# A change to a kernel

A Trainium2 kernel in raw Bass. Each change is traced through the code before it is run; then its result is given, and at the end why.

## The inputs

From the reference program:

~~~python
D_MODEL = 1024
BATCH = 1
SEQ = 1024
DEPTH = 1
DEC_BATCH = 8
DEC_SEQ = 1
PAST_LEN = 1024
PAGE_SIZE = 128
DIL_GROUPS = ((128, 1), (512, 4), (2048, 16))
N_GROUPS = len(DIL_GROUPS)
HEADS_PER_GROUP = 4
ATT_HEADS = N_GROUPS * HEADS_PER_GROUP
ATT_HEAD_DIM = 64
ATT_WIDTH = ATT_HEADS * ATT_HEAD_DIM
ATT_OUT_WIDTH = HEADS_PER_GROUP * ATT_HEAD_DIM
ALIBI_EXP = 8.0
DN_HEADS = 4
DN_HEAD_DIM = 128
DN_WIDTH = DN_HEADS * DN_HEAD_DIM
DN_CONV = 4
DN_CHUNK = 64
DT_MIN = 1e-3
DT_MAX = 1e-1
D_FF = 2816
FFN_CONV = 3
DEEPNORM_ALPHA = (2 * DEPTH) ** 0.25
DEEPNORM_BETA = (8 * DEPTH) ** -0.25
LN_EPS = 1e-5
RMS_EPS = 1e-6
OFF_DN_QKV = 3 * ATT_WIDTH
OFF_DN_Z = OFF_DN_QKV + 3 * DN_WIDTH
OFF_DN_BETA = OFF_DN_Z + DN_WIDTH
OFF_DN_A = OFF_DN_BETA + DN_HEADS
OFF_GATE = OFF_DN_A + DN_HEADS
IN_WIDTH = OFF_GATE + 2 * D_MODEL
kernel_name = 'hybrid_dilated_attn_gated_deltanet_convffn_deepnorm_step'
~~~

The reference program's inputs, by name, type and shape:

~~~text
x_prompt: float32 [1, 1024, 1024]
x_sample: float32 [8, 1, 1024]
cache_kv_w128: float32 [1, 8, 128, 2, 4, 64]
cache_kv_w512: float32 [1, 8, 512, 2, 4, 64]
cache_kv_w2048: float32 [1, 8, 1024, 2, 4, 64]
state_dn_conv: float32 [1, 8, 3, 1536]
state_dn_S: float32 [1, 8, 4, 128, 128]
state_ffn_conv: float32 [1, 8, 2, 2816]
w_in: float32 [1, 1024, 6408]
w_dn_conv: float32 [1, 4, 1536]
dn_a_log: float32 [1, 4]
dn_dt_bias: float32 [1, 4]
dn_onorm_w: float32 [1, 128]
w_att_out: float32 [1, 256, 1024]
w_dn_out: float32 [1, 512, 1024]
w_o: float32 [1, 1024, 1024]
ln1_g: float32 [1, 1024]
ln1_b: float32 [1, 1024]
w_up: float32 [1, 1024, 5632]
w_ffn_conv: float32 [1, 3, 2816]
b_ffn_conv: float32 [1, 2816]
w_down: float32 [1, 2816, 1024]
ln2_g: float32 [1, 1024]
ln2_b: float32 [1, 1024]
~~~

## The kernel

This version passes the check below. Parts that the changes do not touch are left out, as marked.

~~~python
import numpy as np
import concourse.bass as bass
from concourse import mybir
from contextlib import ExitStack
F32 = mybir.dt.float32
F32R = mybir.dt.float32r
ALU = mybir.AluOpType
ACT = mybir.ActivationFunctionType
AX = mybir.AxisListType
P = 128
D_MODEL, SEQ, SAMPLES = 1024, 1024, 8
D_FF = 2816
# ... lines 13 to 35 left out
TILES = SEQ // P
# ... lines 37 to 64 left out
def build(nc, I, O):
    ctx = ExitStack()
    with ctx:
        def sem(name):
            return ctx.enter_context(nc.semaphore(name))
# ... lines 70 to 110 left out
        with middle:
# ... lines 112 to 135 left out
            dqk = held(middle, "dqk", [P, 2, 8, P])
# ... lines 137 to 143 left out
            with part:
# ... lines 145 to 149 left out
                us, XT, S = (held(part, n, [P, 4 * P]) for n in ("us", "XT", "S"))
# ... lines 151 to 185 left out
        B34 = ctx.enter_context(nc.psum_tensor("B34", [P, 2, 512], F32))
# ... lines 187 to 206 left out
        kv_stored = sem("kv_stored")
        conv_step, conv_tanh, conv_out, conv_stored, tail_stored = (
            sem("conv_step"), sem("conv_tanh"), sem("conv_out"), sem("conv_stored"), sem("tail_stored"))
        small_step = sem("small_step")
        sample_rows = sem("sample_rows")
        samp_in, samp_pe, samp_act, samp_dve = sem("samp_in"), sem("samp_pe"), sem("samp_act"), sem("samp_dve")
        dcst_in, dn_in, z_in, att_in = sem("dcst_in"), sem("dn_in"), sem("z_in"), sem("att_in")
        used = sem("used")
        gates_in = [sem("gates_in0"), sem("gates_in1")]
        merged, m_high, m_low, acc_in = sem("merged"), sem("m_high"), sem("m_low"), sem("acc_in")
        ln_sq, ln_sum, ln_stat, ln_var, ln_root, ln_mean, ln_wide, ln_cent, ln_aff, h_high, h_low, ln_step = (
            sem(n) for n in ("ln_sq", "ln_sum", "ln_stat", "ln_var", "ln_root", "ln_mean", "ln_wide", "ln_cent", "ln_aff",
                             "h_high", "h_low", "ln_step"))
        fstate_in, f_zero, a_taken, f_step, f_gelu, f_prod, f_high, f_low = (
            sem(n) for n in ("fstate_in", "f_zero", "a_taken", "f_step", "f_gelu", "f_prod", "f_high", "f_low"))
        y_stored, ftail_stored = sem("y_stored"), sem("ftail_stored")
        last_in = [sem(f"last_in{n}") for n in range(3)]
        ds_in, ds_pe, ds_act, ds_dve, ds_scaled, ds_prod, ds_new, ds_o = (
            sem(n) for n in ("ds_in", "ds_pe", "ds_act", "ds_dve", "ds_scaled", "ds_prod", "ds_new", "ds_o"))
        half_set = sem("half_set")
        values_in = sem("values_in")
        ss_ready, rs_ready = sem("ss_ready"), sem("rs_ready")
        cf_pe, cf_dve, cf_act = sem("cf_pe"), sem("cf_dve"), sem("cf_act")
        g_turned, g_stored, g_in = sem("g_turned"), sem("g_stored"), sem("g_in")
        decay_sum, decay_exp, decay_weighted = sem("decay_sum"), sem("decay_exp"), sem("decay_weighted")
        front_done = sem("front_done")
        squared, k_summed, k_rooted = sem("squared"), sem("k_summed"), sem("k_rooted")
        kd_ready, vp_ready, at_ready = sem("kd_ready"), sem("vp_ready"), sem("at_ready")
        rows_turned, kq_in, v_in = sem("rows_turned"), sem("kq_in"), sem("v_in")
        turned_stored = [sem("turned_stored0"), sem("turned_stored1")]
# ... lines 237 to 244 stand in the diff
            sem("of_high"), sem("of_low"))
        ae_ready, ae_exp, ao_ready, ao_done, ao_high, ao_low = (
            sem("ae_ready"), sem("ae_exp"), sem("ao_ready"), sem("ao_done"), sem("ao_high"), sem("ao_low"))
        gate_stored, dn_step, shifted, state_stored = (
            [sem("gate_stored0"), sem("gate_stored1")], sem("dn_step"), sem("shifted"), sem("state_stored"))
        GT = (0, 12, 6)
        S_FILLS = (5, 3, 21, 33, 4)
        ALL_QKV = 3 * U_DN
        def pairs(eng, first, count):
            with eng.Fori(0, count // 2) as i:
                for half in (0, 1):
                    yield i * 2 + (first + half), half, i
        def peeled(first, count):
            for n in range(first, first + count):
                yield n, n % 2, None
        def after(eng, s, n):
            if not (isinstance(n, int) and n <= 0):
                eng.wait_ge(s, n)
        def bulk(eng):
            yield from peeled(0, 2)
            yield from pairs(eng, 2, U_BLK - 2)
        class Steps:
            def __init__(self, eng, s):
                self.eng, self.s, self.base, self.n = eng, s, 0, 0
            def item(self, index, per):
                self.base, self.n, self.per = index * per, 0, per
            def link(self, ins):
                self.n += 1
                ins.then_inc(self.s, 1)
                self.eng.wait_ge(self.s, self.base + self.n)
# ... lines 275 to 301 left out
            return t.rearrange("p j (d i) -> p j d i", d=2) if g == 2 else t
        def stored_before(b, par, g, n):
            if g == 0:
                return (b - par) * 8
            if g == 1:
                return n[0] * 16 + 64
            return (n - par) * 16 + 128
        LO, HI = slice(0, HB), slice(HB, P)
        QUARTER = [slice(n * QB, (n + 1) * QB) for n in range(4)]
        def quarter_blocks(which=range(4)):
            for h in range(DN_H):
                for n in which:
                    yield h, n, QUARTER[n], slice(h * QB, (h + 1) * QB)
        QUARTERS = 18
        LEVELS = 6
        class Beside:
            def __init__(self, u, par, units, quarter, start_unit):
                self.u, self.par, self.units, self.quarter, self.start_unit, self.c = (
                    u, par, units, quarter, start_unit, 0)
            def run(self, n):
                end = min(self.c + n, QUARTERS * self.units)
                for c in range(self.c, end):
                    x, q = c // QUARTERS, c % QUARTERS
                    if q == 0:
                        self.start_unit(self.u + x, (self.par + x) % 2)
                    self.quarter(self.u + x, (self.par + x) % 2, q // 6, q % 6)
                self.c = end
            def rest(self):
                self.run(QUARTERS * self.units)
        def tiles():
            u = U_GATE + EARLY
# ... lines 333 to 339 stand in the diff
                    yield f, j, 2 * f + j
            for f in range(KT):
                yield f, 2, 2 * KT + f
        MIX_SLICE = 3 * U_MIX
        MIX_USED = 3 * (U_MIX - U_BRANCH)
        MIX_PAIRS = {17: ((0, 0), (0, 1)), 18: ((0, 2),), 19: ((0, 3),), 20: ((1, 0),), 21: ((1, 1),), 22: ((1, 2),)}
        MIX_AFFINE = {19: ((0, 0), (0, 1)), 20: ((0, 2), (0, 3)), 21: ((1, 0),), 22: ((1, 1),), 23: ((1, 2),)}
        def mix_weights(f):
            if f < 2:
                return wh[:, f, :], wl[:, f, :]
            c = slice(f % 2 * KT * P, (f % 2 + 1) * KT * P)
            return tuple(h[:, f // 2 - 1].rearrange("p k t -> p (k t)")[:, c] for h in (hh, hl))
        def last_slices():
            for j in range(THIRDS):
                for f in range(KT):
                    yield j, f, j * KT + f
        LAST_PAIRS = {13: ((0, 0),), 14: ((0, 1),), 16: ((0, 2), (0, 3)), 19: ((1, 0),), 20: ((1, 1),), 21: ((1, 2),)}
        LAST_AFFINE = {14: ((0, 0),), 15: ((0, 1),), 17: ((0, 2), (0, 3)), 20: ((1, 0),), 21: ((1, 1),), 22: ((1, 2),)}
        LN_CENTRED = (PAIRS, THIRDS * PAIRS + PAIRS)
        LAST_SUMS = {5: (0, 1), 6: (2, 3), 7: (4, 5), 8: (6, 7), 15: (14, 15), 16: (), 22: (21, 22), 23: (23,)}
        SUMMED = {}
        for s in range(5, 3 * KT):
            for n in LAST_SUMS.get(s, (s - 1,)):
                SUMMED[n] = s
        def two(q):
            return slice(2 * q, 2 * q + 2)
        def ffn_tiles(eng, f0, n):
            if f0 == 0:
                yield from peeled(0, 2)
                yield from pairs(eng, 2, n - 2)
            else:
# ... lines 371 to 382 left out
        def _(sp):
# ... lines 384 to 417 left out
            for b, par, g, n, prev, kind in blocks_of(sp, next_bias):
# ... lines 419 to 438 left out
                elif g == 1:
# ... lines 440 to 462 left out
            def qk_rows(t):
                sp.dma_start(dqk[:, t % 2], dn_scr[0:8, :, t * P:(t + 1) * P].rearrange("f p t -> p f t")).then_inc(
# ... lines 465 to 468 left out
                sp.dma_start(dv[:], tok_scr[8:12, t * P:(t + 1) * P, :].rearrange("f t e -> t f e")).then_inc(v_in, 16)
            def decays(t):
                sp.dma_start(ET[:].rearrange("p h q -> p (h q)"), g_scr[t:t + 1, :].to_broadcast([P, DN_H * P])).then_inc(
                    g_in, 16)
            load(U_GATE + 2, 0)
            for n in range(2):
                cached(n, vals, values_in)
            sp.wait_ge(g_turned, 1)
            sp.dma_start(g_scr.rearrange("t (h q) -> (t h) q", h=DN_H), gT[:]).then_inc(g_stored, 16)
            for n in range(2, SK // 4):
                cached(n, vals, values_in)
            sp.wait_ge(g_stored, 16)
            decays(0)
            kq_turned(0)
            qk_rows(0)
            v_turned(0)
            for x in range(EARLY - 1):
                load(U_GATE + 3 + x, (x + 1) % 2)
                gate_out(U_GATE + x, x % 2)
            gate_out(U_GATE + EARLY - 1, (EARLY - 1) % 2)
            for i, u, units in tiles():
                load(u + 2, u % 2)
                if i < TILES:
                    if i > 0:
                        sp.wait_ge(ao_low, i + 1)
                    sp.dma_start(abuf[:].rearrange("p g h c -> p g (h c)"),
                                 att_scr[:, i * P:(i + 1) * P, :].rearrange("g t c -> t g c")).then_inc(att_in, 16)
                if i > 0:
                    after(sp, of_ready, i - 1)
                    sp.dma_start(zin[:], dn_scr[12:16, :, (i - 1) * P:i * P].rearrange("f p t -> p f t")).then_inc(z_in, 16)
# ... lines 499 to 505 stand in the diff
                for x in range(1, units):
                    gate_out(u + x - 1, (u + x - 1) % 2)
                    load(u + x + 2, (u + x) % 2)
                if i + 1 < TILES:
                    sp.wait_ge(vp_ready, i + 1)
                    v_turned(i + 1)
                gate_out(u + units - 1, (u + units - 1) % 2)
            sp.wait_ge(s_ready, TILES + 1)
            sp.dma_start(O["pS"], S[:]).then_inc(state_stored, 16)
            def gates_of(f, par):
                sp.dma_start(gates[:, par, :, :], gate_scr[bass.ds(f * 2, 2)].rearrange("g p t -> p g t")).then_inc(
                    gates_in[par], 16)
            sp.wait_ge(of_low, TILES)
            sp.wait_ge(state_stored, 16)
            sp.dma_start(sin[:], dn_scr[:, :, SEQ:TOK].rearrange("f p b -> p f b")).then_inc(ds_in, 16)
            for h in range(DN_H):
                sp.dma_start(sS[:, h], I["sS"][:, h]).then_inc(state_in[h], 16)
            for par in (0, 1):
                sp.wait_ge(gate_stored[par], 16 * 2)
            gates_of(0, 0)
            gates_of(1, 1)
            for u in range(U_BRANCH - BESIDE_SAMPLES, U_BRANCH):
                load(u + 2, u % 2)
                if u + 1 < U_BRANCH:
                    gate_out(u, u % 2)
            for h in range(DN_H):
                sp.wait_ge(ds_new, 2 * h + 2)
                sp.dma_start(O["sS"][:, h], sS[:, h]).then_inc(state_stored, 16)
            gate_out(U_BRANCH - 1, (U_BRANCH - 1) % 2)
            for par in (0, 1):
# ... lines 536 to 651 left out
        def _(pe):
# ... lines 653 to 662 left out
            def slice_start(u, par, j, n=KT):
                after(pe, taken, u * 3 + (j - 2))
# ... lines 665 to 707 left out
            for b, par, g, n, prev, kind in blocks_of(pe):
# ... lines 709 to 712 left out
                after(pe, biased, b)
# ... lines 714 to 722 left out
                after(pe, v_taken, b)
                after(pe, o_taken, b)
# ... lines 725 to 730 left out
                after(pe, pt_taken, b)
# ... lines 732 to 771 left out
            beside.run(S_FILLS[0])
# ... lines 773 to 777 left out
            beside.run(S_FILLS[1])
# ... lines 779 to 785 left out
            beside.run(S_FILLS[2])
# ... lines 787 to 790 left out
                                   start=True, stop=True)
            step(ins)
            pe.wait_ge(samp_dve, 2)
            step(nc.tensor.matmul(B34[0:SAMPLES, 0, 0:4], sm[0:4, 4:6, :].rearrange("p a c -> p (a c)"),
                                  ident[0:4, 0:4], start=True, stop=True))
            pe.wait_ge(samp_dve, 3)
            step(nc.tensor.matmul(B56[:, 0, 0:4], cst[0:SAMPLES, C_R:C_FOLD], sm[0:SAMPLES, 6, :],
                                  start=True, stop=True))
            beside.run(S_FILLS[3])
            pe.wait_ge(samp_dve, 4)
            pe.wait_ge(samp_in, 16 * 7)
            for n in range(3):
                nc.tensor.matmul(B7[0:SAMPLES, 0:256], rt[:], og[:, n, :], start=n == 0, stop=False)
            for n in range(3):
                nc.tensor.matmul(B7[0:SAMPLES, 0:256], ident[0:SAMPLES, 0:SAMPLES], self_p[:, n, :], start=False,
                                 stop=n == 2)
            nc.tensor.matmul(B7[0:SAMPLES, 256:260], rt[:], sm[:, 7, :], start=True, stop=False)
            for n in range(3):
                ins = nc.tensor.matmul(B7[0:SAMPLES, 256:260], ident[0:SAMPLES, 0:SAMPLES], self_s[:, n, :],
                                       start=False, stop=n == 2)
            step(ins)
            beside.run(S_FILLS[4])
            pe.wait_ge(samp_dve, 5)
            for n in range(2):
                ins = nc.tensor.matmul(B34[:, 1, n * SAMPLES:(n + 1) * SAMPLES], o8[:, n * P:(n + 1) * P],
                                       ident[0:SAMPLES, 0:SAMPLES], start=True, stop=True)
            step(ins)
            beside.rest()
            heads = [(h, slice(h * P, (h + 1) * P)) for h in range(DN_H)]
            def turned(t):
                pe.wait_ge(on_ready, t + 1)
# ... lines 822 to 828 stand in the diff
                else:
# ... lines 830 to 839 stand in the diff
                pe.wait_ge(xt_diag, (t + 1) * 2)
                for h, c in heads:
                    ins = nc.tensor.matmul(B34[:, 0, c], XT[:, c], us[:, c], start=True, stop=True)
                ins.then_inc(u_done, 1)
# ... lines 844 to 852 stand in the diff
            for i, u, units in tiles():
                beside = Beside(u, u % 2, units, quarter, start_unit)
                f_turn, f_keys, f_mask, f_x, f_level, f_scan = FILLS[units]
                after(pe, xt_ready, i * (LEVELS + 1))
# ... lines 857 to 867 stand in the diff
                beside.run(f_keys)
                pe.wait_ge(dn_in, 16 * i + 16)
                after(pe, o_ready, i - 1)
                pe.wait_ge(ao_low, i + 1)
                for h, c in heads:
                    nc.tensor.matmul(B34[:, 0, c], dqk[:, i % 2, 4 + h, :], dqk[:, i % 2, 4 + h, :], start=True, stop=True)
                    ins = nc.tensor.matmul(B34[:, 1, c], dqk[:, i % 2, 4 + h, :], dqk[:, i % 2, h, :], start=True,
                                           stop=True)
                ins.then_inc(front_done, 1)
                beside.run(f_mask)
                beside.run(f_x)
                for lv in range(LEVELS):
                    if lv == 0:
                        pe.wait_ge(x_turned, i + 1)
                        pe.wait_ge(lb_ready, i + 1)
                    else:
                        pe.wait_ge(x_added, i * (LEVELS - 1) + lv)
                    if lv < LEVELS - 2:
                        for h, n, r, c in quarter_blocks():
                            ins = nc.tensor.matmul(B56[r, 1, c], Lb[(lv + 1) % 2][r, h, :], X[r, h, :], start=True,
                                                   stop=True)
                    elif lv == LEVELS - 2:
                        for h, n, r, c in quarter_blocks((0, 2)):
                            ins = nc.tensor.matmul(B56[QUARTER[n + 1], 1, c], Lo32[r, h, :], X[r, h, :], start=True,
                                                   stop=True)
                    else:
                        pe.wait_ge(xt_diag, i * 2 + 1)
                        for h in range(DN_H):
# ... lines 896 to 905 stand in the diff
                        pe.wait_ge(s_ready, i + 1)
                        for n in range(2):
# ... lines 908 to 915 stand in the diff
                        after(pe, of_ready, i - 1)
                    if lv < LEVELS - 2:
                        for h, n, r, c in quarter_blocks():
                            ins = nc.tensor.matmul(B7[r, c], Y[r, h, :], XTq[r, h, :], start=True, stop=True)
                    elif lv == LEVELS - 2:
                        for h, n, r, c in quarter_blocks((1,)):
                            ins = nc.tensor.matmul(B56[r, 0, c], XTq[r, h, :], Y[r, h, :], start=True, stop=True)
                        ins.then_inc(z_done, 1)
                        for h, n, r, c in quarter_blocks((1, 3)):
                            ins = nc.tensor.matmul(B7[QUARTER[n - 1], c], Y[r, h, :], XTq[r, h, :], start=True, stop=True)
                    else:
                        for h in range(DN_H):
# ... lines 928 to 933 stand in the diff
            pe.wait_ge(of_low, TILES)
            pe.wait_ge(ds_dve, 1)
            nc.tensor.matmul(B34[:, 0, 0:64], dcst[0:SAMPLES, D_ONE:D_ONE + P],
                             sdiag[:].rearrange("s x b h -> s (x b h)"), start=True, stop=True).then_inc(ds_pe, 1)
            beside.run(3)
            pe.wait_ge(ds_act, 2)
            one = dcst[:, D_ONE:D_ONE + 1]
            nc.tensor.matmul(B34[0:64, 1, 0:1], s64[:, 0, :], one, start=True, stop=True).then_inc(ds_pe, 1)
            beside.run(3)
            pe.wait_ge(rs_ready, 1)
            nc.tensor.matmul(B34[:, 1, 64:128], s64[0:64, 1, 0:1].to_broadcast([64, P]), ident[0:64, 0:64], start=True,
                             stop=True).then_inc(ds_pe, 1)
            beside.run(5)
            pe.wait_ge(ds_dve, 2)
            def sample_out(n):
                h, b0 = n // 2, n % 2 * 4
                pe.wait_ge(ds_new, n + 1)
                for i in range(4):
                    col = h * SAMPLES + b0 + i
                    ins = nc.tensor.matmul(B7[:, col:col + 1], sS[:, h, b0 + i, :], s64[:, 2, col:col + 1], start=True,
                                           stop=True)
                return ins
            for n in range(8):
                h, b0 = n // 2, n % 2 * 4
                pe.wait_ge(ds_scaled, n + 1)
                bank = B56[:, n % 2, :]
                nc.tensor.matmul(bank, dcst[:, D_ONE:D_ONE + P], sdv[:, n % 2].rearrange("p i k -> p (i k)"),
                                 start=True, stop=False)
                for i in range(4):
                    col = h * SAMPLES + b0 + i
                    ins = nc.tensor.matmul(bank[:, i * P:(i + 1) * P], s64[:, 4, col:col + 1].to_broadcast([P, P]),
# ... lines 965 to 968 left out
            beside.run(2)
            sample_out(7).then_inc(ds_o, 1)
            beside.run(2)
            pe.wait_ge(ds_act, 3)
            nc.tensor.matmul(B34[0:32, 1, 0:1], s64[:, 0, 0:32], one, start=True, stop=True).then_inc(ds_pe, 1)
            beside.run(3)
# ... lines 975 to 1109 left out
            for j, f, s in last_slices():
                after(pe, used, before + s - 2)
# ... lines 1112 to 1127 left out
        def _(act):
# ... lines 1129 to 1132 left out
            def high(u, par):
                act.wait_ge(w_in[par], (u - par) * 8 + 16)
                after(act, slice_done, u * 3 - 3)
# ... lines 1136 to 1161 left out
            for b, par, g, n, prev, kind in blocks_of(act):
# ... lines 1163 to 1165 left out
                def take_part(j):
# ... lines 1167 to 1169 left out
                    if j == 0:
                        act.wait_ge(conv_out, b - BLOCKS)
                        if kind == "dn" or isinstance(b, int) and b < 2 * BLOCKS + 6:
                            after(act, turned_stored[par], (b - (BLOCKS + par)) * 32)
# ... lines 1174 to 1176 left out
                after(act, pv_done, b)
                nc.scalar.activation(vtok[:, par, :], B7[:, 0:256], ACT.Copy).then_inc(v_taken, 1)
                act.wait_ge(maxed, b + 1)
                after(act, pt_done, b)
                after(act, o_stored[par], stored_before(b, par, g, n))
# ... lines 1182 to 1188 left out
                after(act, pv_done, b)
# ... lines 1190 to 1196 left out
                if kind != "att":
                    f = b - BLOCKS
                    after(act, conv_stored, f * 16)
# ... lines 1200 to 1202 left out
                elif kind == "z":
# ... lines 1204 to 1211 left out
            def quarter(u, par, j, c):
                if c == 5:
                    act.wait_ge(slice_done, u * 3 + (j + 1))
                    if j == 0:
                        after(act, gate_stored[par], (u - (U_GATE + par)) * 8)
# ... lines 1217 to 1227 left out
            beside.run(S_FILLS[0])
# ... lines 1229 to 1231 left out
            beside.run(S_FILLS[1])
            act.wait_ge(cf_pe, 1)
            nc.scalar.activation(gT[:], B56[0:DN_H * TILES, 0, 0:P], ACT.Copy).then_inc(g_turned, 1)
            nc.scalar.activation(cf[:, 1, 0:32], B7[:, 0:32], ACT.Exp)
            nc.scalar.activation(cf[:, 2, 0:32], B7[:, 32:64], ACT.Exp).then_inc(cf_act, 1)
            act.wait_ge(cf_dve, 1)
            nc.scalar.activation(cf[:, 3, 0:32], cf[:, 3, 0:32], ACT.Exp).then_inc(cf_act, 1)
            nc.scalar.activation(onh[:], cst[:, C_ON:C_ON + 1], ACT.Copy, scale=0.5).then_inc(cf_act, 1)
            beside.run(S_FILLS[2])
            act.wait_ge(samp_pe, 5)
            act.wait_ge(samp_dve, 3)
            act.wait_ge(small_step, SMALL_S)
            nc.scalar.activation(ssc[:], ssc[:], ACT.Exp)
            nc.scalar.activation(self_s[:], self_s[:], ACT.Exp).then_inc(samp_act, 1)
            def decay_of(t):
                act.wait_ge(decay_sum, t + 1)
                for h in range(DN_H):
                    ins = nc.scalar.activation(ET[:, h, :], ET[:, h, :], ACT.Exp,
                                               bias=cf[:, 4, t * DN_H + h:t * DN_H + h + 1])
                ins.then_inc(decay_exp, 1)
            def squares(t):
                act.wait_ge(kq_in, 16 * t + 16)
                nc.scalar.activation(sqk[:], qkt[:, 4:8, :], ACT.Square, scale=0.5).then_inc(squared, 1)
                nc.scalar.activation(qkt[:, 0:4, :], qkt[:, 0:4, :], ACT.Square, scale=0.5).then_inc(squared, 1)
            beside.run(S_FILLS[3])
            act.wait_ge(cf_dve, 2)
            decay_of(0)
            beside.run(S_FILLS[4])
            act.wait_ge(samp_pe, 7)
            osp = B34[:, 1, 0:2 * SAMPLES].rearrange("p (n b) -> p n b", n=2)
            nc.scalar.activation(oh[:, 0:2, SEQ:TOK], osp, ACT.Copy).then_inc(ao_high, 1)
            act.wait_ge(samp_dve, 5)
# ... lines 1264 to 1270 stand in the diff
                                               scale=cf[:, 1, t * DN_H + h:t * DN_H + h + 1])
                ins.then_inc(qs_taken, 1)
            def update_of(t):
                act.wait_ge(u_done, t + 1)
                nc.scalar.activation(us[:], B34[:, 0, :], ACT.Copy, scale=-1.0).then_inc(u_taken, 1)
            def key_sides(t):
                act.wait_ge(decay_weighted, t + 1)
                for h in range(DN_H):
                    ins = nc.scalar.activation(kd[:, t % 2, h, :], qkt[:, 4 + h, :], ACT.Identity, bias=0.0,
                                               scale=rn[:, 11, h:h + 1])
                ins.then_inc(kd_ready, 1)
            def value_sides(t):
                act.wait_ge(k_rooted, t + 1)
                act.wait_ge(v_in, 16 * t + 16)
                for h in range(DN_H):
                    ins = nc.scalar.activation(vp[:, t % 2, h, :], dv[:, h, :], ACT.Identity, bias=0.0,
                                               scale=rn[:, 2, h:h + 1])
                ins.then_inc(vp_ready, 1)
            def out_squares(t):
                act.wait_ge(o_ready, t + 1)
                nc.scalar.activation(sqq[:], of[:], ACT.Square).then_inc(o_squared, 1)
            def out_high(t):
                act.wait_ge(of_ready, t + 1)
                nc.scalar.activation(oh[:, 2:6, t * P:(t + 1) * P], of[:], ACT.Copy).then_inc(of_high, 1)
            def start_unless_last(last):
                def start(u, par):
                    if u != last:
                        start_unit(u, par)
                return start
            for i, u, units in tiles():
                last = u + units - 1
                beside = Beside(u, u % 2, units, quarter, start_unless_last(last if i < TILES else None))
                f_turn, f_keys, f_mask, f_x, f_level, f_scan = FILLS[units]
                if i == TILES:
                    out_high(TILES - 2)
                    decayed_out(TILES - 1)
                    beside.run(5)
                    update_of(TILES - 1)
                    beside.run(3)
                    out_squares(TILES - 1)
                    beside.rest()
                    out_high(TILES - 1)
                    break
                if i > 1:
                    out_high(i - 2)
                beside.run(f_keys)
                beside.run(f_mask)
                beside.run(f_x)
                for lv in range(LEVELS):
                    act.wait_ge(y_done, i * LEVELS + (lv + 1))
                    if lv < LEVELS - 1:
                        nc.scalar.activation(Y[:], four(B56[:, 1, 0:4 * QB]), ACT.Copy).then_inc(y_taken, 1)
                    else:
                        nc.scalar.activation(Yw[HI], four(B56[HI, 1, 0:4 * HB]), ACT.Copy).then_inc(y_taken, 1)
                    if lv == LEVELS - 2:
                        act.wait_ge(x_added, i * (LEVELS - 1) + lv)
                        act.wait_ge(xt_ready, i * (LEVELS + 1) + (lv + 1))
                        after(act, u_done, i)
                        for n in range(2):
                            nc.scalar.activation(Xw[QUARTER[n], :, n * QB:(n + 1) * QB], X[QUARTER[n]], ACT.Copy)
                        for n in (2, 3):
                            ins = nc.scalar.activation(XTf[QUARTER[n], :, n * QB:(n + 1) * QB], XTq[QUARTER[n]], ACT.Copy)
                        ins.then_inc(xt_diag, 1)
# ... lines 1334 to 1355 stand in the diff
                nc.scalar.activation(oh[:, 0:2, i * P:(i + 1) * P], B34[:, 0, 0:256].rearrange(
                    "p (n k) -> p n k", n=2), ACT.Copy).then_inc(ao_high, 1)
                if i + 1 < TILES:
                    squares(i + 1)
                beside.rest()
            beside = Beside(U_BRANCH - BESIDE_SAMPLES, (U_BRANCH - BESIDE_SAMPLES) % 2, BESIDE_SAMPLES, quarter, start_unit)
            beside.run(12)
            nc.scalar.activation(babuf[0:SAMPLES, 6, TILES, :], babuf[0:SAMPLES, 1, TILES, :], ACT.Exp).then_inc(
                ds_act, 1)
            beside.run(3)
            act.wait_ge(ds_in, 16)
            nc.scalar.activation(s64[:, 0, :], sin[:, 0:8, :].rearrange("p h b -> p (h b)"), ACT.Square,
                                 scale=0.5).then_inc(ds_act, 1)
            beside.run(10)
            act.wait_ge(ds_o, 1)
            nc.scalar.activation(s64[:, 0, 0:32], B7[:, 0:32], ACT.Square).then_inc(ds_act, 1)
            beside.rest()
            act.wait_ge(of_ready, TILES + 1)
            nc.scalar.activation(oh[:, 2:6, SEQ:TOK], sof[:], ACT.Copy).then_inc(of_high, 1)
            def merge_high(f):
                for j in range(THIRDS):
                    act.wait_ge(merged, f * 3 + (j + 1))
                    nc.scalar.activation(xh[:, bass.ds(f, 1), third(j)].squeeze(1), cc[:, third(j)], ACT.Copy,
                                         scale=0.5).then_inc(m_high, 1)
            for f, par, _ in pairs(act, 0, KT):
                high(f + (U_BRANCH + 1), 1 - par)
                merge_high(f)
            def square(f, j, s, count):
                act.wait_ge(used, count)
                dst = power[:, third(j)] if f == 0 else ab[:, s % 3 * TW:(s % 3 + 1) * TW]
                nc.scalar.activation(dst, acc[:, f, third(j)], ACT.Square).then_inc(ln_sq, 1)
            def affine(ln, j, q):
                act.wait_ge(ln_cent, (ln * THIRDS + j) * PAIRS + q + 1)
                for f in (2 * q, 2 * q + 1):
                    g, b = (C_G1, C_B1) if ln == 0 else (C_G2, C_B2)
                    ins = nc.scalar.activation(acc[:, f, third(j)], acc[:, f, third(j)], ACT.Identity,
                                               bias=cst[:, b + f:b + f + 1], scale=cst[:, g + f:g + f + 1])
# ... lines 1393 to 1425 left out
            for n, f0, u0, before in pieces():
                for p, par, i in ffn_tiles(act, f0, n):
# ... lines 1428 to 1430 left out
                    after(act, f_step, F * FFN_STEPS)
# ... lines 1432 to 1449 left out
            for u in range(U_LAST + 1, UNITS):
# ... lines 1451 to 1453 left out
                elif n % 2 == 0:
# ... lines 1455 to 1467 left out
        def _(dve):
# ... lines 1469 to 1520 left out
            for b, par, g, n, prev, kind in blocks_of(dve):
# ... lines 1522 to 1524 left out
                after(dve, s_done, b)
# ... lines 1526 to 1530 left out
                after(dve, v_done, b)
# ... lines 1532 to 1534 left out
                after(dve, exped, b)
# ... lines 1536 to 1540 left out
                after(dve, o_taken, b)
# ... lines 1542 to 1569 left out
                after(dve, o_stored[par], stored_before(b, par, g, n))
# ... lines 1571 to 1646 left out
            nc.vector.memset(S[:], 0.0).then_inc(s_ready, 1)
# ... lines 1648 to 1668 left out
                dn.link(nc.vector.tensor_reduce(small(5), qkt[:, 0:4, :], AX.X, ALU.add))
                dn.link(nc.vector.tensor_scalar(small(6 + t % 2), small(5), 4.0 * DN_D * RMS_EPS,
                                                4.0 * DN_D * RMS_EPS * RMS_EPS, ALU.mult, ALU.add))
            def masks(t):
                eg, ekd = coefs(t)[1], coefs(t)[3]
                dve.wait_ge(decay_exp, t + 1)
                nc.vector.tensor_tensor(small(11), small(4), ekd, ALU.mult)
                nc.vector.tensor_tensor(Ew[:], ET[:], per_head(small(4)), ALU.mult).then_inc(decay_weighted, 1)
                if t > 1:
                    out_gated(t - 2)
                dve.wait_ge(decay_weighted, t + 1)
                dve.wait_ge(front_done, t + 1)
                for r in QUARTER:
                    ins = nc.vector.tensor_tensor(LTq[r], LT4[r, :, r], Ew[r, :, r], ALU.mult)
                dn.link(ins)
                dn.link(nc.vector.tensor_tensor(XTq[:], LTq[:], lev(0), ALU.mult))
                nc.vector.tensor_tensor(XTq[:], XTq[:], fourth(D_IDQ), ALU.add).then_inc(xt_ready, 1)
                nc.vector.tensor_tensor(Lb[1][:], LTq[:], lev(1), ALU.mult).then_inc(lb_ready, 1)
                dve.wait_ge(xt_ready, t * (LEVELS + 1) + 1)
                nc.vector.transpose(X[:].rearrange("p h k -> p (h k)"), XTq[:].rearrange("p h k -> p (h k)")).then_inc(
                    x_turned, 1)
                for n in (0, 2):
                    r, c = QUARTER[n], QUARTER[n + 1]
                    nc.vector.scalar_tensor_tensor(Lo32[r], LT4[r, :, c], -1.0, Ew[r, :, c], ALU.mult, ALU.mult)
            def late_masks(t):
                nc.vector.scalar_tensor_tensor(Loff[LO], LT4[LO, :, HB:P], -1.0, Ew[LO, :, HB:P], ALU.mult, ALU.mult)
                nc.vector.tensor_tensor(heads4(ATm[:, t % 2]), AT4, Ew[:], ALU.mult).then_inc(at_ready, 1)
            def residual(t):
                eg = coefs(t)[1]
                dve.wait_ge(ks_done, t + 1)
                dve.wait_ge(vp_ready, t + 1)
# ... lines 1700 to 1706 stand in the diff
                nc.vector.tensor_tensor(S[:], S[:], B34[:, 0, :], ALU.add).then_inc(s_ready, 1)
                dve.wait_ge(qs_taken, t + 1)
                nc.vector.tensor_tensor(of[:], of[:], AT4, ALU.add).then_inc(o_ready, 1)
            def out_norms(t):
                dve.wait_ge(o_squared, t + 1)
                dn.link(nc.vector.tensor_reduce(small(8), sqq[:], AX.X, ALU.add))
                nc.vector.scalar_tensor_tensor(small(9), small(8), 1.0 / DN_D, small(6 + t % 2), ALU.mult, ALU.add).then_inc(
                    o_summed, 1)
            def out_scaled(t):
                dve.wait_ge(o_rooted, t + 1)
                nc.vector.tensor_tensor(of[:], of[:], per_head(small(10)), ALU.mult).then_inc(on_ready, 1)
            def out_gated(t):
                dve.wait_ge(on_done, t + 1)
                dve.wait_ge(z_in, t * 16 + 16)
                nc.vector.scalar_tensor_tensor(of[:], ON4, onh[:], zin[:], ALU.mult, ALU.mult).then_inc(of_ready, 1)
            def out_low(t):
                dve.wait_ge(of_high, t + 1)
                nc.vector.tensor_tensor(ol[:, 2:6, t * P:(t + 1) * P], of[:], oh[:, 2:6, t * P:(t + 1) * P].bitcast(F32),
                                        ALU.subtract).then_inc(of_low, 1)
            key_norms(0)
            for i, _, _ in tiles():
                if i == TILES:
                    out_scaled(TILES - 2)
                    out_gated(TILES - 2)
                    out_low(TILES - 2)
                    residual(TILES - 1)
                    decayed_state(TILES - 1)
                    new_state(TILES - 1)
                    out_norms(TILES - 1)
                    out_scaled(TILES - 1)
# ... lines 1737 to 1742 left out
                for lv in range(LEVELS):
                    if lv + 2 < LEVELS - 1:
                        after(dve, y_done, i * LEVELS + lv)
# ... lines 1746 to 1758 left out
                    elif lv == LEVELS - 2:
                        after(dve, u_done, i)
# ... lines 1761 to 1764 left out
                    else:
                        after(dve, u_done, i)
# ... lines 1767 to 1857 left out
            for f, par, i in pairs(dve, 0, KT):
                dve.wait_ge(gates_in[par], (f - par) * 8 + 16)
                after(dve, m_low, f * 3)
# ... lines 1861 to 1927 left out
            for n, f0, u0, before in pieces():
                for p, par, i in ffn_tiles(dve, f0, n):
# ... lines 1930 to 1932 left out
                    after(dve, f_low, F)
# ... lines 1934 to 2099 left out
    ins = {name[3:]: nc.dram_tensor(name, a.shape, mybir.dt.from_np(a.dtype), kind="ExternalInput").ap()
           for name, a in arrays.items()}
# ... lines 2102 to 2106 left out
~~~

## The check

Each version is built for the chip and then run in the instruction-level simulator with its race detector on. The run must end, and the outputs must be finite and agree with the reference within bounds. A version can fail by a data race, a semaphore race, a deadlock, NaN or inf, wrong values, a read of memory that it has not written, or a refusal by the build. The simulator fills memory that was never written with NaN and refuses most reads of bytes that still belong to an earlier tile.

## Change 1, to the kernel above

~~~diff
--- before.py
+++ after.py
@@ -237,8 +237,8 @@
         lb_ready, xt_ready, xt_diag = sem("lb_ready"), sem("xt_ready"), sem("xt_diag")
         x_turned, y_done, y_taken, z_done, x_added, zt_done = (
             sem("x_turned"), sem("y_done"), sem("y_taken"), sem("z_done"), sem("x_added"), sem("zt_done"))
-        ks_done, r_ready, qs_taken, u_done, u_taken, od_done, o_ready, s_ready = (
-            sem("ks_done"), sem("r_ready"), sem("qs_taken"), sem("u_done"), sem("u_taken"), sem("od_done"),
+        ks_done, qs_done, r_ready, qs_taken, u_done, u_taken, od_done, o_ready, s_ready = (
+            sem("ks_done"), sem("qs_done"), sem("r_ready"), sem("qs_taken"), sem("u_done"), sem("u_taken"), sem("od_done"),
             sem("o_ready"), sem("s_ready"))
         o_squared, o_summed, o_rooted, on_ready, on_done, of_ready, of_high, of_low = (
             sem("o_squared"), sem("o_summed"), sem("o_rooted"), sem("on_ready"), sem("on_done"), sem("of_ready"),
@@ -333,7 +333,7 @@
             for i, n in enumerate(BESIDE_TILE):
                 yield i, u, n
                 u += n
-        FILLS = {1: (0, 0, 4, 0, (2, 0, 2, 2, 0, 2), 2), 2: (0, 0, 8, 0, (3, 1, 3, 2, 1, 3), 4)}
+        FILLS = {1: (0, 0, 4, 0, (1, 1, 2, 1, 1, 1), (1, 1, 1, 1, 0, 0)), 2: (0, 0, 8, 0, (2, 2, 2, 2, 2, 2), (2, 2, 2, 2, 0, 0))}
         def mix_slices():
             for f in range(KT):
                 for j in (0, 1):
@@ -499,7 +499,7 @@
                 if i + 1 < TILES:
                     sp.wait_ge(decay_weighted, i + 1)
                     decays(i + 1)
-                    after(sp, ks_done, i)
+                    after(sp, qs_done, i)
                     qk_rows(i + 1)
                     sp.wait_ge(kd_ready, i + 1)
                     kq_turned(i + 1)
@@ -822,7 +822,7 @@
                 for h, c in heads:
                     ins = nc.tensor.transpose(B7[:, c], of[:, h, :], ident)
                 ins.then_inc(on_done, 1)
-            def state_read(t):
+            def keys_read(t):
                 pe.wait_ge(s_ready, t + 1)
                 if t + 1 < TILES:
                     pe.wait_ge(at_ready, t + 2)
@@ -830,10 +830,12 @@
                     pe.wait_ge(ao_low, TILES + 1)
                     pe.wait_ge(of_ready, TILES - 1)
                 for h, c in heads:
-                    nc.tensor.matmul(B34[:, 0, c], dqk[:, t % 2, 4 + h, :], S[:, c], start=True, stop=True)
+                    ins = nc.tensor.matmul(B34[:, 0, c], dqk[:, t % 2, 4 + h, :], S[:, c], start=True, stop=True)
+                ins.then_inc(ks_done, 1)
+            def queries_read(t):
                 for h, c in heads:
                     ins = nc.tensor.matmul(B34[:, 1, c], dqk[:, t % 2, h, :], S[:, c], start=True, stop=True)
-                ins.then_inc(ks_done, 1)
+                ins.then_inc(qs_done, 1)
             def updates(t):
                 pe.wait_ge(r_ready, t + 1)
                 pe.wait_ge(xt_ready, (t + 1) * (LEVELS + 1))
@@ -844,9 +846,10 @@
             def outputs(t):
                 pe.wait_ge(u_taken, t + 1)
                 pe.wait_ge(qs_taken, t + 1)
-                pe.wait_ge(kd_ready, t + 1)
                 for h, c in heads:
                     nc.tensor.matmul(B34[:, 1, c], ATm[:, t % 2, c], us[:, c], start=True, stop=True)
+            def state_adds(t):
+                pe.wait_ge(kd_ready, t + 1)
                 for h, c in heads:
                     ins = nc.tensor.matmul(B34[:, 0, c], kd[:, t % 2, h, :], us[:, c], start=True, stop=True)
                 ins.then_inc(od_done, 1)
@@ -857,11 +860,13 @@
                 if i > 1:
                     turned(i - 2)
                 if i == TILES:
-                    state_read(TILES - 1)
+                    keys_read(TILES - 1)
+                    queries_read(TILES - 1)
                     beside.run(5)
                     updates(TILES - 1)
                     beside.run(3)
                     outputs(TILES - 1)
+                    state_adds(TILES - 1)
                     beside.rest()
                     turned(TILES - 1)
                     break
@@ -896,10 +901,6 @@
                             ins = nc.tensor.matmul(B56[HI, 1, h * HB:(h + 1) * HB], Loff[LO, h, :], Xw[LO, h, :],
                                                    start=True, stop=True)
                     ins.then_inc(y_done, 1)
-                    if i > 0 and lv in (1, 3, 4):
-                        if lv == 1:
-                            beside.run(f_level[lv])
-                        (state_read, updates, outputs)[lv // 2 if lv < 4 else 2](i - 1)
                     if lv == 5:
                         beside.run(f_level[lv])
                         pe.wait_ge(ao_ready, i + 1)
@@ -908,8 +909,12 @@
                             ins = nc.tensor.transpose(B34[:, 0, n * P:(n + 1) * P], ao[:].rearrange(
                                 "p h e -> p (h e)")[:, n * P:(n + 1) * P], ident)
                         ins.then_inc(ao_done, 1)
-                    if lv not in (1, 5) or i == 0 and lv == 1:
-                        beside.run(f_level[lv] + (2 if i == 0 and lv in (1, 3, 4) else 0))
+                    elif i > 0 and lv == 1:
+                        keys_read(i - 1)
+                    elif i > 0 and lv == 3:
+                        outputs(i - 1)
+                    else:
+                        beside.run(f_level[lv])
                     pe.wait_ge(y_taken, i * LEVELS + (lv + 1))
                     pe.wait_ge(xt_ready, i * (LEVELS + 1) + (lv + 1))
                     if lv == 0:
@@ -928,6 +933,14 @@
                             ins = nc.tensor.matmul(B7[LO, h * HB:(h + 1) * HB], Yw[HI, h, :], XTf[HI, h, HB:P],
                                                    start=True, stop=True)
                     ins.then_inc(zt_done, 1)
+                    if i > 0 and lv == 1:
+                        queries_read(i - 1)
+                    elif i > 0 and lv == 2:
+                        updates(i - 1)
+                    elif i > 0 and lv == 3:
+                        state_adds(i - 1)
+                    else:
+                        beside.run(f_scan[lv])
                 beside.rest()
             beside = Beside(U_BRANCH - BESIDE_SAMPLES, (U_BRANCH - BESIDE_SAMPLES) % 2, BESIDE_SAMPLES, quarter, start_unit)
             beside.run(12)
@@ -1264,7 +1277,7 @@
             squares(0)
             beside.rest()
             def decayed_out(t):
-                act.wait_ge(ks_done, t + 1)
+                act.wait_ge(qs_done, t + 1)
                 after(act, of_low, t)
                 for h in range(DN_H):
                     ins = nc.scalar.activation(of[:, h, :], B34[:, 1, h * P:(h + 1) * P], ACT.Identity, bias=0.0,
@@ -1334,22 +1347,24 @@
                         for n in (0, 1):
                             ins = nc.scalar.activation(XTf[QUARTER[n], :, n * QB:(n + 1) * QB], XTq[QUARTER[n]], ACT.Copy)
                         ins.then_inc(xt_diag, 1)
-                    if i > 0 and lv == 1:
-                        decayed_out(i - 1)
-                    if i > 0 and lv == 3:
-                        update_of(i - 1)
-                    beside.run(f_level[lv] + (2 if i == 0 and lv in (1, 3, 4) else 0))
+                    if i == 0 or lv not in (1, 3):
+                        beside.run(f_level[lv])
                     if lv == 0:
                         act.wait_ge(ae_ready, i + 1)
                         nc.scalar.activation(amx[:, 1:4, :], amx[:, 1:4, :], ACT.Exp).then_inc(ae_exp, 1)
+                        value_sides(i)
+                    if i > 0 and lv == 1:
+                        decayed_out(i - 1)
                     if lv == 2:
                         key_sides(i)
+                        if i > 0:
+                            update_of(i - 1)
                     if lv == 3 and i + 1 < TILES:
                         decay_of(i + 1)
                     if lv == 4:
                         start_unit(last, last % 2)
-                    if lv == 5:
-                        value_sides(i)
+                    if i == 0 or lv not in (1, 2, 3):
+                        beside.run(f_scan[lv])
                 if i > 0:
                     out_squares(i - 1)
                 act.wait_ge(ao_done, i + 1)
@@ -1700,7 +1715,7 @@
                 dn.link(nc.vector.tensor_tensor(heads4(us[:]), LT4, per_head(eg), ALU.mult))
                 nc.vector.tensor_tensor(heads4(us[:]), heads4(us[:]), vp[:, t % 2], ALU.subtract).then_inc(r_ready, 1)
             def decayed_state(t):
-                dve.wait_ge(ks_done, t + 1)
+                dve.wait_ge(qs_done, t + 1)
                 dn.link(nc.vector.tensor_tensor(heads4(S[:]), heads4(S[:]), per_head(coefs(t)[2]), ALU.mult))
             def new_state(t):
                 dve.wait_ge(od_done, t + 1)
~~~

### Trace

1. Hunks in order.
 - Semaphores: `qs_done` is added; nine names stand against nine `sem(...)` calls in the same order.
 - `FILLS`: new `f_level` tuples; `f_scan` turns from a number into a six-tuple.
 - SP: `qk_rows(i + 1)` waits on `qs_done` instead of `ks_done`.
 - PE: `state_read` splits into `keys_read` (B34 bank 0, `ks_done`) and `queries_read` (B34 bank 1, `qs_done`); `outputs` splits, with `state_adds` (bank 0, `od_done`) taking the `kd_ready` wait; the calls move within the level loop, and `beside.run(f_scan[lv])` is added.
 - ACT: `decayed_out` waits `qs_done`; `update_of` moves from level 3 to level 2; `value_sides` moves from level 5 to level 0; fills move.
 - DVE: `decayed_state` waits `qs_done`.

2. Banks, PE order for tile i > 0. Level 1: Y, `keys_read(i-1)`, the B7 matmuls, `queries_read(i-1)`. Level 2: Y, fill, B7, `updates(i-1)`. Level 3: Y, `outputs(i-1)`, B7, `state_adds(i-1)`. Is bank 0 or 1 still being read when overwritten? `keys_read` keeps `pe.wait_ge(at_ready, t + 2)`. For i = 1, t = 0 that is `at_ready` 2, raised by the last instruction of `late_masks(1)`, which reads AT4 after the LT4 reads. `queries_read` has no wait of its own but stands behind that one on PE. Bank 0 is written by PE while nothing of the old mask remains in use.

3. Can `queries_read` in bank 1 collide with DVE's `residual` reading LT4? `residual` waits `ks_done` and takes LT4, the keys' bank 0; queries write bank 1. The Trainium skill's PSUM page makes a collision a matter of the same bank and quadrant. The banks differ, so this overlap is legal. Next, `updates` writes bank 0 only after `r_ready >= t + 1`, and the instruction raising `r_ready` follows a linked read of LT4. `outputs` writes bank 1 after `qs_taken >= t + 1`, the last of ACT's four bank 1 reads. `state_adds` writes bank 0 after `outputs` waited on `u_taken`, ACT's read of bank 0.

4. Consumers of the split signals. `new_state` waits `od_done`, now raised by `state_adds` alone, and reads both banks. `outputs` is earlier on PE, and the TensorE page says matmuls complete in program order, so `od_done` covers bank 1. The same rule makes `qs_done` cover the key reads: `decayed_state` rewriting S, and SP rewriting `dqk[:, (i+1) % 2]` with `after(sp, qs_done, i)`, both follow every read by tile i-1. At i = 0 that wait is skipped; at i = 1 it asks 1, from `queries_read(0)`.

5. Can PE and DVE block each other through the later `qs_done`? It needs the level 1 B7 matmuls: `y_taken` i*6+2, raised by ACT before `decayed_out`, and `xt_ready` i*7+2, a level 0 product of DVE. Question: could DVE sit in `decayed_state(i-1)` before raising it? `residual` before it needs `ks_done`, which follows Y of level 1, which waits `x_added` i*5+1, also a level 0 product. The DVE level lines that place `residual` are left out; nothing printed puts it between the two level 0 products.

6. `updates` one phase earlier: `r_ready` i is now needed after B7 of level 2, formerly after Y of level 3 but before B7 of level 3. DVE therefore had to raise it without B7 of level 3. The only new requirement is that `residual` not depend on Y of level 3, and its printed waits are `ks_done` and `vp_ready`. ACT at level 2 does `key_sides(i)`, then waits `u_done` i; `kd_ready` therefore still reaches SP. PE then issues Y of level 3 and waits `u_taken` i in `outputs`. No cycle.

7. Overwrites after the earlier `updates`. XT of tile i-1 is read with `xt_diag` 2*i, completed in the previous tile; ACT's level 4 rewrite has `after(act, u_done, i)`, and DVE has the same at levels 4 and 5. `us` is rewritten by `update_of` after `u_done`, and the next `residual` comes after the next `ks_done`, later on PE than `state_adds`. These are ordered.

8. `value_sides(i)` at level 0. It waits `k_rooted` i+1 and `v_in` 16*i+16. Who loads `dv` for tile i? SP's `v_turned(i)`, in its tile i-1 pass after `vp_ready` i, one `gate_out` per earlier unit and the loads. ACT is through all of tile i-1 by then, level 4 `start_unit(last)` and `beside.rest()` included, so those waits do not point at tile i. For i = 0 the load is before the loop. Buffer `vp[:, i % 2]` was last read by `residual(i-2)`; ACT waited `u_done` i-1 in tile i-1, behind `r_ready` i-1. `rn[:, 2]` is read earlier than before, after `k_rooted`. `residual(i-1)` uses the other parity and `vp_ready` i.

9. Fill counts, PE against ACT, units 2, i > 0: both start 8, reach 10 and 12 at level 0, stay 12 at level 1, 14 at level 2, 14 at level 3, 16 at level 4, 18 at level 5. Units 1: 4, 6, 6, 7, 7, 8, 9. The level 2 step there is `f_level[2]` = 2, not 1: corrected, 4, 6, 6, 8, 8, 9, 10 on both. At i = 0 both run both tuples in every level. PE's slice start asks `taken` only for slices three back; ACT at `c == 5` waits a slice whose quarters PE runs at the matching place, with `y_taken` already given.

10. ACT's `start_unit(last)` at level 4: its body is left out, but `high(u, par)` waits `slice_done` u*3-3. If it prepares last+1, then with two units the first must be complete. With two units and i > 0, PE formerly had 18 quarters at level 4; now 16, reaching 18 only in level 5's fill. Does PE reach that without ACT? Y of level 5 needs `xt_diag` i*2+1, issued by ACT before `start_unit`, and `x_added` from DVE. DVE's loop is `for i, _, _ in tiles()`, taking no unit, so no printed DVE step waits on the next unit's weights. Quarters 16 and 17 belong to a slice already started, and the fill precedes `ao_ready`. ACT is released.

11. Last pass, i = 8: `keys_read(7)`, `queries_read(7)`, then `updates`, `outputs`, `state_adds`; `decayed_out(7)` waits `qs_done` 8, matching eight increments. `qs_done` has one producer and monotonic waits. Matmul operands are the same ones as before, all legal.

12. Weighing: no fault follows from the printed lines. The riskiest new access is `queries_read` writing bank 1 beside DVE's read of bank 0, closed by the bank split and `at_ready`; the riskiest order is step 10, closed by `xt_diag` preceding `start_unit`. The residual doubt is a cycle through the omitted DVE or weight-preparation lines. The forecast is a pass.

Verdict before the run: it passes the check (chance of passing: 82 in 100).

### Result

The version passed the check. It also gave the right result on a Trainium2 chip.

## Why change 1 passed

A near version failed with a data race:

~~~text
RaceCondition: Single-core race (core 0)
WRITE(rn) without proper synchronization with prior op READ(rn) which is Activation instruction #383, but this WRITE is only synchronized with Activation instructions through #381.
Prior Instruction I-10731 : ACT Activation wait:S[v_in]>=16 out=[dt.float32@vp_set:[[1024, 128], [1, 128]]] in=[dt.float32@dv_set:[[512, 128], [1, 128]], 0, dt.float32@rn_set+8:[[48, 128], [1, 1]], 0] func=ActivationFunctionType.Identity 
Current Instruction I-968 :  PL TensorTensor wait:S[k_summed]>=2 out=[dt.float32@rn_set+8:[[48, 128], [1, 4]]] in=[dt.float32@rn_set+4:[[48, 128], [1, 4]], dt.float32@phalf_set:[[4, 128], [1, 4]]] op=AluOpType.pow  update:S[k_rooted]++1
~~~

From that version to this one:

~~~diff
--- before.py
+++ after.py
@@ -1353,4 +1353,5 @@
                         act.wait_ge(ae_ready, i + 1)
                         nc.scalar.activation(amx[:, 1:4, :], amx[:, 1:4, :], ACT.Exp).then_inc(ae_exp, 1)
+                        value_sides(i)
                     if i > 0 and lv == 1:
                         decayed_out(i - 1)
@@ -1372,5 +1373,4 @@
                 if i + 1 < TILES:
                     squares(i + 1)
-                value_sides(i)
                 beside.rest()
             beside = Beside(U_BRANCH - BESIDE_SAMPLES, (U_BRANCH - BESIDE_SAMPLES) % 2, BESIDE_SAMPLES, quarter, start_unit)
~~~

The tightest spot is `rn[:, 2, h:h + 1]`, which `value_sides(t)` reads as its scale. Pool rewrites those four columns for the next tile: the message's write covers `rn_set+8`, waits `S[k_summed]>=2` and raises `k_rooted`. That wait is fed, likely through DVE's left-out `key_norms` lines, by `squares(i + 1)`, whose activations raise `squared`. So a tile's reads of those columns must precede the next tile's `squares` on ACT.

Here `value_sides(i)` stands at level 0 and `squares(i + 1)` after the level loop; ScalarE's queue is strict FIFO by the Trainium skill's PSUM page. In the passing kernel `value_sides(i)` stood at level 5, also before `squares`, so the move up keeps the order.

The near version called `value_sides(i)` after `squares(i + 1)`. Its message names the pair: Activation #383, waiting `S[v_in]>=16` (tile 0), reads `rn_set+8`, and Pool's write is ordered only with activations through #381, likely the first Square of `squares(1)`. Nothing held Pool until the read was done. The deciding rule comes from the code's order and the message.

The split reads hold as well: `queries_read` stands behind `keys_read`'s waits (`at_ready`, or `ao_low` and `of_ready` in the last pass), and `od_done` covers `outputs` by matmul order.

The trace in hindsight. The forecast was right. No step carried the near version's hazard: step 8 says "`rn[:, 2]` is read earlier than before, after `k_rooted`", which is true but covers only the value's arrival, not Pool's next rewrite. What closes it is `value_sides(i)` before `squares(i + 1)`. Step 9's first row, "4, 6, 6, 7, 7, 8, 9", is false, as the step itself corrects: 4, 6, 6, 8, 8, 9, 10. The other counts hold: 10, 12, 12, 14, 14, 16, 18 for two units with i > 0, and eight `qs_done` increments. Steps 5, 6 and 10 rested on left-out DVE or weight lines, step 3 on an unprinted definition of `LT4`; the run settles their doubts for the simulator, and the chip run gave the right result.

To carry over. When a call that reads a single-buffered scale is moved within an engine's stream, check it against the instruction on that stream that starts the next tile's rewrite, as well as against the semaphore that announces the value.
